# Two transformer-style blocks with attention, state-space, MoE and gated FFN layers

A Trainium2 kernel in Tile, and a series of changes to it. Each change is traced through the code, then its result is given.

The kernel keeps the activations `xs` as eight [128, 512] tiles and passes them through mixers, a mixture of experts, a gated feed-forward part (`ffn`) and a final gate (`ple`). Most projections go through `lin`, which takes weight blocks of up to 1024 columns, each split by `wload` into high and low float32r halves `wh` and `wl` and either popped from the list `first` or loaded on the spot, and accumulates three matmuls per 128 rows into a PSUM tile `ps`. `ahead` loads blocks early and queues them in `first`, which is a plain first-in, first-out Python list that carries no source names. The state-space tables are built piecewise by the generator `s5_setup`, stepped between projections of `ffn`, and pass through the DRAM tiles `k_d`, `w_d`, `v_d` and `tab_d` to `mixer3`. Semaphores and slots come from the framework's dependency tracking: a tile waits for the readers of the tile that held its slot before.

## The inputs

The reference program's inputs, by name, type and shape:

~~~text
x: float32 [1, 512, 1024]
c: float32 [1, 1024]
ada_w: float32 [2, 1024, 6144]
ada_b: float32 [2, 6144]
norm1_w: float32 [2, 1024]
norm2_w: float32 [2, 1024]
mix_w_in: float32 [1, 1024, 2048]
pool_w: float32 [1, 4, 128, 128]
pool_scale: float32 [1, 512]
rel_bias: float32 [1, 8, 513]
mix_w_out: float32 [1, 1024, 1024]
ssm_w_in: float32 [1, 1024, 6176]
ssm_conv_w: float32 [1, 4, 4096]
ssm_conv_b: float32 [1, 4096]
ssm_dt_bias: float32 [1, 32]
ssm_A_log: float32 [1, 32]
ssm_D: float32 [1, 32]
ssm_norm_w: float32 [1, 2048]
ssm_w_out: float32 [1, 2048, 1024]
moe_w_group: float32 [2, 1024, 4]
moe_b_group: float32 [2, 4]
moe_w_expert: float32 [2, 1024, 4, 8]
moe_b_expert: float32 [2, 4, 8]
moe_w1: float32 [2, 32, 1024, 128]
moe_w3: float32 [2, 32, 1024, 128]
moe_w2: float32 [2, 32, 128, 1024]
final_norm_w: float32 [1024]
p_2: float32 [2, 1, 512, 256]
norm_mix_2: float32 [2, 1024]
norm_ffn_2: float32 [2, 1024]
ev_w_in_2: float32 [1, 1024, 2568]
ev_b_fgate_2: float32 [1, 8]
ev_q_norm_2: float32 [1, 64]
ev_k_norm_2: float32 [1, 64]
ev_v_norm_2: float32 [1, 512]
ev_w_spatial_2: float32 [1, 4, 128, 128]
ev_b_spatial_2: float32 [1, 4, 128]
ev_w_out_2: float32 [1, 1024, 1024]
od_a_re_2: float32 [1, 64, 64]
od_a_im_2: float32 [1, 64, 64]
od_log_dt_2: float32 [1, 64]
od_b_re_2: float32 [1, 64, 64, 16]
od_b_im_2: float32 [1, 64, 64, 16]
od_c_re_2: float32 [1, 64, 16, 64]
od_c_im_2: float32 [1, 64, 16, 64]
od_d_2: float32 [1, 1024]
od_w_glu_2: float32 [1, 1024, 2048]
ffn_w_up_2: float32 [2, 1024, 5632]
ffn_conv_w_2: float32 [2, 3, 5632]
ffn_conv_b_2: float32 [2, 5632]
ffn_w_down_2: float32 [2, 2816, 1024]
ple_w_proj_2: float32 [2, 256, 1024]
ple_w_gate_2: float32 [2, 1024, 1024]
~~~

## The kernel

This version passes the check below. Parts that the changes do not touch are left out, as marked.

~~~python
import math
from contextlib import ExitStack
import numpy as np
import concourse.bass as bass
import concourse.tile as tile
from concourse import mybir
F32 = mybir.dt.float32
F32R = mybir.dt.float32r
I32 = mybir.dt.int32
AF = mybir.ActivationFunctionType
ALU = mybir.AluOpType
PSUM = bass.MemoryType.PSUM
DRAM = bass.MemoryType.DRAM
ADD, MUL, SUB, MAX, MIN = ALU.add, ALU.mult, ALU.subtract, ALU.max, ALU.min
T = 512
EPS = 1e-6
CAP = 128
MOE_W = 4
ENG = [mybir.EngineType.PE, mybir.EngineType.DVE, mybir.EngineType.Activation, mybir.EngineType.Pool]
def _pack(w):
    k, n = w.shape
    return np.ascontiguousarray(
        w.reshape(k // 128, 128, n // 128, 128).transpose(2, 1, 0, 3)).reshape(n // 128, 128, k)
def _pack_tail(w):
    k, n = w.shape
    return np.ascontiguousarray(w.reshape(k // 128, 128, n).transpose(1, 0, 2)).reshape(128, k // 128 * n)
def _col(v):
    return v.reshape(-1, 128).T
def _padcol(v):
    return np.concatenate([v.reshape(-1, 1), np.zeros((128 - v.size, 1), np.float32)])
_COLS = {}
def layout(i):
# ... lines 33 to 36 left out
    def col(name, m):
        nonlocal at
        _COLS[name] = (at, m.shape[1])
        at += m.shape[1]
        cols.append(m)
# ... lines 42 to 61 left out
    col("qg", np.tile(f["ev_q_norm_2"][0], 2).reshape(128, 1))
    col("kg", np.tile(f["ev_k_norm_2"][0], 2).reshape(128, 1))
# ... lines 64 to 95 left out
    def pair(v):
        return v.reshape((32, 2, 64) + v.shape[2:]).transpose((1, 2, 0) + tuple(range(3, v.ndim + 1)))
# ... lines 98 to 106 left out
def build(tc, A, out, dbg=None, upto=None, cap=CAP):
    with ExitStack() as ctx:
        _build(ctx, tc, A, out, dbg or {}, upto, cap)
def _build(ctx, tc, A, out, dbg, upto, cap):
    nc = tc.nc
    V, S, G, PE = nc.vector, nc.scalar, nc.gpsimd, nc.tensor
    def pool(stack, name, **kw):
        return stack.enter_context(tc.tile_pool(name=name, bufs=1, reuse_waits="tile", **kw))
# ... lines 115 to 119 left out
    def tl(p, shape, tag, bufs=1, dt=F32):
        return p.tile(list(shape), dt, name=tag, tag=tag, bufs=bufs)
    def f_(tag="f", bufs=8, n=T):
        return tl(fp, [128, n], tag, bufs)
    phase = {}
    def ps_(tag="ps", bufs=3):
        return tl(pp if tag in ("ps", "pm") else phase["px"], [128, T], tag, bufs)
    def dump(name, aps):
        if name in dbg:
            for c, ap in enumerate(aps):
                nc.sync.dma_start(dbg[name][c], ap)
    cols = tl(cp, A["cols"].shape, "cols")
    nc.scalar.dma_start(cols, A["cols"])
    def C(name, j=0, n=1):
        o = _COLS[name][0]
        return cols[:, o + j:o + j + n]
# ... lines 136 to 163 left out
    def split(src, hi, lo, scale=None):
        if scale is None:
            S.activation(hi, src, AF.Copy)
            V.tensor_tensor(lo, src, hi.bitcast(F32), op=SUB)
        else:
            S.activation(hi, src, AF.Copy, scale=scale)
            V.scalar_tensor_tensor(lo, src, scale, hi.bitcast(F32), op0=MUL, op1=SUB)
    def hl(p, bufs, src=None, scale=None):
        hi = tl(p, [128, T], "hi", bufs, F32R)
        lo = tl(p, [128, T], "lo", bufs, F32R)
        if src is not None:
            split(src, hi, lo, scale)
        return hi, lo
    def wload(src, n, parts=1):
        w = tl(wp, [128, 1024], "w", 3)
        nc.sync.dma_start(w[:, :n] if parts == 1 else w[:, :n].rearrange("p (a k) -> p a k", a=parts), src)
        wh = tl(wp, [128, 1024], "wh", 2, F32R)
        wl = tl(wp, [128, 1024], "wl", 2, F32R)
        split(w[:, :n], wh[:, :n], wl[:, :n])
        return wh, wl
    first = []
    def ahead(*srcs):
        first.extend(wload(*s) for s in srcs)
    def lin(src, acts, m=128, ps=None):
        if ps is None:
            ps = ps_()
        nk = len(acts)
        k = 0
        while k < nk:
            n = min(8, nk - k)
            wh, wl = first.pop(0) if first else wload(src[:, k * m:(k + n) * m], n * m)
            for j in range(n):
                h, l = acts[k + j]
                a, b = wh[:, j * m:(j + 1) * m], wl[:, j * m:(j + 1) * m]
                last = k + j == nk - 1
                PE.matmul(ps[:m], a, h, start=(k + j == 0), stop=False)
                PE.matmul(ps[:m], a, l, start=False, stop=False)
                PE.matmul(ps[:m], b, h, start=False, stop=last)
            k += n
        return ps
    def newton(v, n, tag):
        i = tl(fp, [128, n], tag + "i", 2, I32)
        V.tensor_scalar(i, v.bitcast(I32), 1, None, op0=ALU.logical_shift_right)
        y = tl(fp, [128, n], tag + "y", 2)
        V.tensor_scalar(y.bitcast(I32), i, -1.0, float(0x5f3759df), op0=MUL, op1=ADD)
        t = tl(fp, [128, n], tag + "t", 2)
        for _ in range(3):
            V.tensor_tensor(t, y, y, op=MUL)
            V.scalar_tensor_tensor(t, t, -0.5, v, op0=MUL, op1=MUL)
            V.scalar_tensor_tensor(y, t, 1.5, y, op0=ADD, op1=MUL)
        return y
    def sumsq(srcs, scale=None):
        acc = f_("acc", 1)
        for c, x in enumerate(srcs):
            q = acc if c == 0 else f_()
            if scale is None:
                S.activation(q, x, AF.Square)
            else:
                S.activation(q, x, AF.Square, scale=scale[:, c:c + 1])
            if c:
                V.tensor_tensor(acc, acc, q, op=ADD)
        st = ps_("pm", 2)
        for i in range(4):
            PE.matmul(st[:, i:i + 1], acc[:, i * 128:(i + 1) * 128], ones[:, 0:1], start=True, stop=True)
        return st
    def rstd_of(st, n=1024.0, eps=EPS, w=4, tag="rs"):
        v = tl(fp, [128, w], tag + "v", 2)
        V.tensor_scalar(v, st[:, :w], 1.0 / n, eps, op0=MUL, op1=ADD)
        return newton(v, w, tag)
    def bcast(y, tag="rb", bufs=1, p_=None):
        p = ps_("pm", 2)
        for i in range(4):
            PE.transpose(p[:, i * 128:(i + 1) * 128], y[:, i:i + 1].to_broadcast([128, 128]), ident)
        if tag is None:
            return p
        r = tl(p_ or fp, [128, T], tag, bufs)
        S.activation(r, p, AF.Copy)
        return r
    cact = tl(cp, [128, 8], "cact")
    S.activation(cact, C("c", 0, 8), AF.Silu)
    mods = [tl(cp, [128, 48], f"mod{l}") for l in range(2)]
    def modulate(l, seg, st):
        o = slice(seg * 8, seg * 8 + 8)
        V.tensor_tensor(mods[l][:, o], st[:, :8], C(f"ada_b{l}", seg * 8, 8), op=ADD)
        if seg in (1, 4):
            n = C(f"n1_{l}", 0, 8) if seg == 1 else C(f"n2_{l}", 0, 8)
            V.scalar_tensor_tensor(mods[l][:, o], mods[l][:, o], 1.0, n, op0=ADD, op1=MUL)
    def ada(l, seg, eng, p, bufs=2, lag=0):
        acc = tl(p, [128, 1024], "acc" + ("v" if eng is V else "g"), bufs // 8 or 1)
        for k in range(8):
            w = tl(p, [128, 1024], "aw", bufs)
            nc.sync.dma_start(w, A["ada_w"][l, k * 128:(k + 1) * 128, seg * 1024:(seg + 1) * 1024])
            if k == 0:
                eng.tensor_scalar(acc, w, cact[:, 0:1], 1.0, op0=MUL, op1=MUL)
# ... lines 258 to 285 left out
    def chain(*gens):
        for g in gens:
            yield from g
    def step(g, n=1):
        for _ in range(n):
            next(g, None)
    def drain(g):
        for _ in g:
            pass
    def mod(l, seg, c):
        return mods[l][:, seg * 8 + c:seg * 8 + c + 1]
    def norm_mod(l, p, bufs, rb=None):
        if rb is None:
            rb = bcast(rstd_of(sumsq(xs)))
        acts = []
        for c in range(8):
            t = f_()
            V.scalar_tensor_tensor(t, xs[c], mod(l, 1, c), rb, op0=MUL, op1=MUL)
            h, lo = hl(p, bufs)
            S.activation(h, t, AF.Identity, bias=mod(l, 0, c))
            V.scalar_tensor_tensor(lo, t, mod(l, 0, c), h.bitcast(F32), op0=ADD, op1=SUB)
            acts.append((h, lo))
        return acts
    def residual(l, seg, c, ps):
        V.scalar_tensor_tensor(xs[c], ps, mod(l, seg, c), xs[c], op0=MUL, op1=ADD)
    def v_rows(vT, vt, c):
        p = ps_("pm", 2)
        for j in range(4):
            PE.transpose(p[:, j * 128:(j + 1) * 128], vT[:, j * 128:(j + 1) * 128], ident)
        V.tensor_copy(vt[:, :, c * 128:(c + 1) * 128], p.rearrange("p (j f) -> p j f", j=4))
    def attend(ap, c, qT, kT, vt, biases, o):
        def values(i, pts):
            for j in range(i + 1):
                for h in range(2):
                    f = (2 * c + h) * 64
                    PE.matmul(o[64 * h:64 * h + 64, i * 128:(i + 1) * 128], vt[:, j, f:f + 64],
                              pts[h][:, j * 128:(j + 1) * 128], start=(j == 0), stop=(j == i))
# ... lines 323 to 351 left out
    def mixer0(rb):
        with ExitStack() as st:
# ... lines 354 to 366 left out
            def pooled(g):
                ps = ps_()
                PE.matmul(ps, pw[:, g], ys[g], start=True, stop=True)
                mixed[g] = hl(op, 12, ps, C("psc", g))
            for g in range(4):
                w = 2 << g
                u = f_()
                S.activation(u, lin(A["w_mi"][g], acts), AF.Copy)
                cur = u
                for e in range(g + 1):
# ... lines 377 to 391 left out
            for c in range(4):
                lq = lin(A["w_mi"][4 + c], acts)
                if c == 0:
                    pooled(2)
                    pooled(3)
                q = tl(ap, [128, T], "q", 2)
                S.activation(q, lq, AF.Copy, scale=0.125)
                k = tl(ap, [128, T], "k", 2)
                S.activation(k, lin(A["w_mi"][8 + c], acts), AF.Copy)
                v = f_()
                S.activation(v, lin(A["w_mi"][12 + c], acts), AF.Copy)
                v_rows(v, vt, c)
                o = ps_("po", 1)
                bs = []
                for h in (2 * c, 2 * c + 1):
                    b = tl(ap, [128, T], "bias", 2)
                    nc.sync.dma_start(b[:, :448], A["rel"][h][:, :448])
                    nc.sync.dma_start(b[64:, 448:], A["rel"][h][64:, 448:])
                    V.memset(b[0:64, 448:512], -1e30)
                    bs.append(lambda i, b=b: [(0, 128 * (i + 1), b[:, 384 - 128 * i:])])
                attend(ap, c, q, k, vt, bs, o)
                step(av, 6)
                step(ag, 4)
                mixed[4 + c] = hl(op, 12, o)
            dump("mixed", [m[0].bitcast(F32) for m in mixed])
            for n in range(8):
                step(av, 2)
                step(ag, 2)
                residual(0, 2, n, lin(A["w_mo"][n], mixed))
            drain(av)
            drain(ag)
        dump("xm0", xs)
    desc = tl(cp, [128, 8], "desc")
    G.iota(desc, pattern=[[-1, 8]], base=8, channel_multiplier=0, allow_small_or_imprecise_dtypes=True)
    io = tl(cp, [128, 128], "io")
    G.iota(io, pattern=[[1, 128]], base=0, channel_multiplier=0, allow_small_or_imprecise_dtypes=True)
    tok = tl(cp, [128, 4], "tok")
    G.iota(tok, pattern=[[128, 4]], base=0, channel_multiplier=1, allow_small_or_imprecise_dtypes=True)
    srows = tl(dp, [512, 1024], "srows")
    srows2 = tl(dp, [1024, 1024], "srows2")
    pp_d = tl(dp, [2, 8, 128, T], "pp_d")
    def ple_proj(l, p):
        hi = tl(p, [128, 1024], "wh", 1, F32R)
        lo = tl(p, [128, 1024], "wl", 1, F32R)
        for k in range(2):
            t = f_()
            nc.sync.dma_start(t, A["p"][l][:, k])
            split(t, hi[:, k * T:(k + 1) * T], lo[:, k * T:(k + 1) * T])
        acts = [(hi[:, k * T:(k + 1) * T], lo[:, k * T:(k + 1) * T]) for k in range(2)]
        for n in range(8):
# ... lines 442 to 444 left out
            t = f_()
            S.activation(t, lin(A[f"w_pp{l}"][n], acts), AF.Copy, scale=0.5)
            nc.sync.dma_start(pp_d[l, n], t)
            yield
    def moe(l, mp):
        with ExitStack() as st:
# ... lines 451 to 457 left out
            h2 = [yT[c // 4].rearrange("p c t -> p (c t)")[:, c % 4 * T:(c % 4 + 1) * T] for c in range(8)]
            rb = bcast(rstd_of(sumsq(xs)))
            wr = tl(ep, [128, 8, 64], "wr")
            nc.scalar.dma_start(wr, A["w_r"][l])
            br = tl(ep, [128, 36], "br")
            nc.scalar.dma_start(br, A["b_r"][l].partition_broadcast(128))
            lp = ps_("pa", 2)
            for c in range(8):
                t = f_()
                V.scalar_tensor_tensor(t, xs[c], mod(l, 4, c), rb, op0=MUL, op1=MUL)
                S.activation(h2[c], t, AF.Identity, bias=mod(l, 3, c))
                o = c % 2 * 64
# ... lines 470 to 479 left out
            def b3(a, n):
                return a[:, :, None].to_broadcast([128, 4, n])
            def first_max(v, n, tag):
                m = tl(ep, [128, 4], tag + "m")
                V.tensor_reduce(m, v, axis=mybir.AxisListType.X, op=MAX)
                o = tl(ep, [128, 4, n], tag + "o")
                V.tensor_tensor(o, v, b3(m, n), op=ALU.is_ge)
                d = desc[:, 8 - n:][:, None, :].to_broadcast([128, 4, n])
                V.tensor_tensor(o, o, d, op=MUL)
                k = tl(ep, [128, 4], tag + "k")
                V.tensor_reduce(k, o, axis=mybir.AxisListType.X, op=MAX)
                V.tensor_tensor(o, o, b3(k, n), op=ALU.is_equal)
                return m, o
# ... lines 493 to 563 left out
            P = tl(ep, [128, 8, 128], "hh", 2, F32R).bitcast(F32)
            V.tensor_tensor(P, io[:, None, :].to_broadcast([128, 8, 128]), pf[:, :, None].to_broadcast([128, 8, 128]),
                            op=ALU.is_equal)
            Q = tl(ep, [128, 2, 4, 8], "Q")
# ... lines 568 to 598 left out
            def weights(src):
                ws = [tl(mp, [128, 1024], "we", MOE_W) for _ in range(2)] + [tl(wp, [128, 1024], "w", 3)]
                for n in range(3):
                    nc.sync.dma_start(ws[n], src[:, n * 1024:(n + 1) * 1024])
                return ws
            def second(w2, hd, v):
                for q in range(2):
                    p = ps_()
                    for c in range(4):
                        PE.matmul(p[:, c * 128:(c + 1) * 128], w2[:, (4 * q + c) * 128:(4 * q + c + 1) * 128], hd,
                                  start=True, stop=True)
                    o = yT[q][:, :, bass.ds(v, 128)]
                    pv = p.rearrange("p (c t) -> p c t", c=4)
                    if q:
                        S.activation(o, pv, AF.Copy)
                    else:
                        V.tensor_copy(o, pv)
            def place(w, e):
                return nc.values_load(ow[0:1, w, e], engines=ENG, min_val=0, max_val=1024)
            def begin(e):
                v = place(0, slice(e, e + 1))
                ws = weights(A["w_ex"][l, e])
                hh = tl(ep, [128, 8, 128], "hh", 2, F32R)
                hl_ = tl(ep, [128, 8, 128], "hl", 2, F32R)
                win = hT[:, :, bass.ds(v, 128)]
                S.activation(hh, win, AF.Copy)
                G.tensor_tensor(hl_, win, hh.bitcast(F32), op=SUB)
                return ws, v, hh, hl_
            turn = [0]
            def halves(w):
                p, n = (ep, 1) if turn[0] % 3 == 2 else (wp, 2)
                turn[0] += 1
                wh = tl(p, [128, 1024], "wh", n, F32R)
                wl = tl(p, [128, 1024], "wl", n, F32R)
                split(w, wh, wl)
                return wh, wl
            def turned(hd):
                p = ps_("pm", 2)
                PE.transpose(p[:, 0:128], hd, ident)
                ht = tl(ep, [128, 128], "ht", 2)
                S.activation(ht, p[:, 0:128], AF.Copy)
                return ht
# ... lines 641 to 722 left out
    def mixer1(upto):
        with ExitStack() as st:
# ... lines 725 to 757 left out
            def conv(ci, bufs):
                ps = lin(A["w_si"][16 + ci], acts)
                c = tl(ap, [128, T], "cv", bufs)
                S.activation(c, ps, AF.Identity, scale=hw[:, 3, ci:ci + 1], bias=hw[:, 4, ci:ci + 1])
                for d in (1, 2, 3):
                    V.scalar_tensor_tensor(c[:, d:], ps[:, :T - d], hw[:, 3 - d, ci:ci + 1], c[:, d:], op0=MUL, op1=ADD)
                t = f_()
                S.activation(t, c, AF.Tanh)
                V.scalar_tensor_tensor(c, t, 1.0, c, op0=ADD, op1=MUL)
                return c
# ... lines 768 to 770 left out
            for g in range(8):
# ... lines 772 to 775 left out
                X = [conv(2 * g + j, 4) for j in range(2)]
# ... lines 777 to 796 left out
                for i in range(4):
# ... lines 798 to 802 left out
                    M = tl(ap, [128, 4, 128], "M", 1)
# ... lines 804 to 813 left out
                    for rr in ((0, 1), (2, 3)):
                        for r in rr:
                            PE.matmul(o[r], xd[:, i, r], M[:, r], start=True, stop=(i == 0))
                        if i:
                            for r in rr:
                                PE.matmul(o[r], prev[:, r], cs[:, r], start=False, stop=True)
                    if i < 3:
                        xe = tl(ap, [128, 4, 64], "xe", 1)
                        V.tensor_tensor(xe, xd[:, i], de[:, i][:, :, None].to_broadcast([128, 4, 64]), op=MUL)
                        sp = ps_("pa", 1)
                        PE.matmul(sp[:, :256], Br[:, i], xe.rearrange("p r d -> p (r d)"), start=True, stop=True)
                        spv = sp[:, :256].rearrange("p (r d) -> p r d", r=4)
                        nx = tl(ap, [128, 4, 64], "st", 2)
                        if i == 0:
                            V.tensor_copy(nx, spv)
                        else:
                            V.tensor_tensor(nx, prev, dl[:, i][:, :, None].to_broadcast([128, 4, 64]), op=MUL)
                            V.tensor_tensor(nx, nx, spv, op=ADD)
                        prev = nx
                gs = []
                for j in range(2):
                    c = 2 * g + j
                    y = tl(ap, [128, T], "y", 2)
                    V.scalar_tensor_tensor(y, X[j], C("sD", c), yp[j], op0=MUL, op1=ADD)
                    zp = lin(A["w_si"][c], acts)
                    t = f_()
                    S.activation(t, zp, AF.Tanh, scale=0.5)
                    V.scalar_tensor_tensor(t, t, 1.0, zp, op0=ADD, op1=MUL)
                    V.tensor_tensor(y, y, t, op=MUL)
                    gs.append(y)
                rb = bcast(rstd_of(sumsq(gs), 256.0, 4 * EPS), None)
                for j in range(2):
                    V.scalar_tensor_tensor(gs[j], gs[j], C("snw", 2 * g + j), rb, op0=MUL, op1=MUL)
                    outs.append(hl(op, 10, gs[j]))
                step(ag, 5)
                if g % 4 == 3:
                    if g == 7:
                        drain(ag)
                    for n in range(8):
                        residual(1, 2, n, lin(A["w_so"][n][:, 1024 * (g // 4):], outs))
                    outs = []
        dump("xm1", xs)
    k_d = tl(dp, [64, 16, 240], "k_d")
    t_d = tl(dp, [8, 16, 64, 128], "t_d")
    w_d = tl(dp, [128, 32, 2, 128], "w_d")
    v_d = tl(dp, [128, 32, 2, 128], "v_d")
    tab_d = tl(dp, [128, 3, 32, 64], "tab_d")
    u_d = tl(dp, [64, 16, 8, 64], "u_d")
    y_d = tl(dp, [64, 16, 8, 64], "y_d")
    def s5_factors(op, ap):
        od = tl(ap, [128, 3, 32], "od")
        nc.scalar.dma_start(od, A["od_s"])
        lr, li = od[:, 0], od[:, 1]
        def n_(tag, shape=(128, 32), p=ap):
            return tl(p, shape, tag)
        def tt(o, a, b, op):
            V.tensor_tensor(o, a, b, op=op)
        ki = tl(ap, [128, 32], "s_ki", 1, I32)
        kf, q, q2 = n_("s_kf"), n_("s_q"), n_("s_q2")
        def reduce(r, unit, parts):
            V.tensor_scalar(ki, r, 1.0 / unit, None, op0=MUL)
            V.tensor_copy(kf, ki)
            for c in parts:
                V.scalar_tensor_tensor(r, kf, -c, r, op0=MUL, op1=ADD)
        def series(o, z, cs):
            V.tensor_scalar(o, z, cs[-1], cs[-2], op0=MUL, op1=ADD)
            for c in cs[-3::-1]:
                V.tensor_tensor(o, o, z, op=MUL)
                V.tensor_scalar(o, o, c, None, op0=ADD)
        def exp_of(o, z):
            V.tensor_scalar(z, z, -87.0, 88.0, op0=MAX, op1=MIN)
            reduce(z, math.log(2.0), (0.693359375, -2.1219444e-4))
            series(o, z, [1.0 / math.factorial(n) for n in range(11)])
            V.tensor_scalar(ki, kf, 127.0, 8388608.0, op0=ADD, op1=MUL)
            V.tensor_tensor(o, o, ki.bitcast(F32), op=MUL)
# ... lines 889 to 952 left out
        for c in range(8):
            nc.scalar.dma_start(k_d.rearrange("g c m -> (g c) m")[c * 128:(c + 1) * 128, 0:112], z)
        return pw, uc, us, mag, cr, ci
    def s5_setup(ap, pw, uc, us, mag, cr, ci):
        def tt(o, a, b, op):
            G.tensor_tensor(o, a, b, op=op)
        for q in range(8):
            gq = slice(4 * q, 4 * q + 4)
            om = tl(ap, [128, 4, 4, 16], "s_om", 2)
            G.dma_start(om, A["od_m"][:, :, gq])
            x = tl(ap, [128, 4, 9, 16], "s_x")
            def cmul(re, im, pr, pi_, mr, mi, x, nmi=None):
                tt(re, pr, mr, MUL)
                tt(x, pi_, mi, MUL)
                tt(re, re, x, SUB)
                tt(im, pr, mi if nmi is None else nmi, MUL)
                tt(x, pi_, mr, MUL)
                tt(im, im, x, ADD if nmi is None else SUB)
            def wide(a, shape):
                return a[:, :, :, None].to_broadcast(shape)
            bb = tl(ap, [128, 2, 4, 16], "s_bb", 2)
            xb = tl(ap, [128, 4, 16], "s_xb")
            csh = [128, 4, 16]
            cmul(bb[:, 0], bb[:, 1], cr[:, gq, None].to_broadcast(csh), ci[:, gq, None].to_broadcast(csh),
                 om[:, 0], om[:, 1], xb)
            gsh, vsh = [128, 4, 8, 16], [128, 4, 9, 16]
            gr, gi_ = tl(ap, gsh, "s_gr", 2), tl(ap, gsh, "s_gi", 2)
            cmul(gr, gi_, wide(pw[:, gq, 0:8, 0], gsh), wide(pw[:, gq, 0:8, 1], gsh),
                 bb[:, 0, :, None, :].to_broadcast(gsh), bb[:, 1, :, None, :].to_broadcast(gsh), x[:, :, 0:8])
            vr, vi = tl(ap, vsh, "s_vr", 2), tl(ap, vsh, "s_vi", 2)
            G.tensor_scalar(xb, om[:, 3], -1.0, 0.0, op0=MUL, op1=ADD)
            cmul(vr, vi, wide(pw[:, gq, :, 0], vsh), wide(pw[:, gq, :, 1], vsh),
                 om[:, 2, :, None, :].to_broadcast(vsh), om[:, 3, :, None, :].to_broadcast(vsh), x,
                 xb[:, :, None, :].to_broadcast(vsh))
            for a, v in ((0, vr), (1, vi)):
                G.dma_start(v_d[:, gq, a].rearrange("p g (m c) -> p g m c", c=16), v[:, :, 1:9])
            tb = tl(ap, [128, 3, 4, 64], "s_tab")
# ... lines 990 to 998 left out
            G.memset(tb[:, 2, :, 0:1], 0.0)
            G.dma_start(tab_d[:, :, gq], tb)
            yield
            for h in range(2):
                p = ps_("pm", 2)
                for g in range(2):
                    for a, m in ((0, gr), (1, gi_)):
                        PE.transpose(p[:, (2 * g + a) * 128:(2 * g + a + 1) * 128],
                                     m[:, 2 * h + g].rearrange("p l c -> p (l c)"), ident)
                w = tl(ap, [128, 2, 2, 128], "s_w", 1)
                S.activation(w.rearrange("p g a m -> p (g a m)"), p, AF.Copy)
                g0 = 4 * q + 2 * h
                for l in range(8):
                    nc.scalar.dma_start(w_d[16 * (7 - l):16 * (7 - l) + 16, g0:g0 + 2], w[16 * l:16 * l + 16])
            for ab in range(2):
                pr = slice(64 * ab, 64 * ab + 64)
                p = ps_("pm", 2)
                for e in range(4):
                    o = p[:16, e * 128:(e + 1) * 128]
                    PE.matmul(o, bb[pr, 0, e], vr[pr, e, 0:8].rearrange("p m c -> p (m c)"), start=True, stop=False)
                    PE.matmul(o, bb[pr, 1, e], vi[pr, e, 0:8].rearrange("p m c -> p (m c)"), start=False, stop=True)
                k = tl(ap, [16, 4, 128], "s_k", 1)
                S.activation(k.rearrange("p g m -> p (g m)"), p[:16], AF.Copy)
                g0 = 8 * q + ab
                nc.scalar.dma_start(k_d[g0:g0 + 7:2, :, 112:240].rearrange("g c m -> c g m"), k)
            yield
        for t in range(8):
            nc.scalar.dma_start(t_d[t], k_d[:, :, 112 - 16 * t:240 - 16 * t].rearrange("g c m -> c g m"))
    def mixer3():
        with ExitStack() as st:
            phase["px"] = pool(st, "px3", space=PSUM)
            ap = pool(st, "mix3")
            hp = pool(st, "h3")
            bp = pool(st, "s5")
            rb = bcast(rstd_of(sumsq(xs)))
            us, U, acts = [], [], []
            for c in range(8):
                u = tl(ap, [128, 8, 64], f"u{c}")
                V.scalar_tensor_tensor(u.rearrange("p t j -> p j t"), xs[c].rearrange("p (j t) -> p j t", t=8),
                                       C("nm_1", c), rb.rearrange("p (j t) -> p j t", t=8), op0=MUL, op1=MUL)
                nc.sync.dma_start(u_d[8 * c:8 * c + 8].rearrange("g c t j -> (g c) (t j)"), u.rearrange("p t j -> p (t j)"))
                us.append(u)
                if c % 2:
                    q = c // 2
                    x = tl(bp, [128, 16, 64], f"U{q}")
                    for t in range(8):
                        (nc.scalar if t % 2 else nc.sync).dma_start(x[16 * t:16 * t + 16], u_d[16 * q:16 * q + 16, :, t].rearrange("g c j -> c g j"))
                    U.append(x)
            def states(q):
                w = tl(bp, [128, 8, 2, 128], "w5", 4)
                G.dma_start(w, w_d[:, 8 * q:8 * q + 8])
                tb = tl(bp, [128, 3, 8, 64], "tab", 2)
                G.dma_start(tb, tab_d[:, :, 8 * q:8 * q + 8])
                s = []
                for a in range(2):
                    p = ps_()
                    for e in range(8):
                        for ab in range(2):
                            PE.matmul(p[64 * ab:64 * ab + 64, e * 64:e * 64 + 64], w[:, e, a, 64 * ab:64 * ab + 64],
                                      U[q][:, 2 * e + ab], start=True, stop=True)
                    s.append(p)
                tr, ti, rr = (tb[:, i].rearrange("p g j -> p (g j)") for i in range(3))
                X = tl(bp, [128, 2, 8, 64], "X", 2)
                V.memset(X[:, :, :, 0:1], 0.0)
                b, m = [], []
                for a in range(2):
                    b.append(tl(bp, [128, T], f"b{a}", 2))
                    m.append(tl(bp, [128, T], f"m{a}", 1))
                    V.tensor_tensor(b[a], s[a], tr, op=MUL)
                    V.tensor_tensor(m[a], s[1 - a], ti, op=MUL)
                    V.tensor_tensor(b[a], b[a], m[a], op=SUB if a else ADD)
                    V.tensor_tensor_scan(b[a], rr, b[a], 0.0, op0=MUL, op1=ADD)
                for a in range(2):
                    o = X[:, a, :, 1:]
                    v = [y.rearrange("p (g j) -> p g j", g=8)[:, :, :63] for y in (b[0], b[1], m[a])]
                    V.tensor_tensor(o, v[a], tb[:, 0, :, :63], op=MUL)
                    V.tensor_tensor(v[2], v[1 - a], tb[:, 1, :, :63], op=MUL)
                    V.tensor_tensor(o, o, v[2], op=ADD if a else SUB)
                return X
            def outputs(q, X):
                tm = tl(bp, [128, 16, 128], "w5", 4)
                G.dma_start(tm, t_d[:, :, 16 * q:16 * q + 16].rearrange("t c g m -> (t c) g m"))
                v = tl(bp, [128, 8, 2, 128], "w5", 4)
                G.dma_start(v, v_d[:, 8 * q:8 * q + 8])
                for ab in range(2):
                    pr = slice(64 * ab, 64 * ab + 64)
                    p = ps_("py", 2)
                    for e in range(8):
                        o = p[:, e * 64:e * 64 + 64]
                        PE.matmul(o, tm[:, 2 * e + ab], U[q][:, 2 * e + ab], start=True, stop=False)
                        for a in range(2):
                            PE.matmul(o, v[pr, e, a], X[pr, a, e], start=False, stop=(a == 1))
                    y = tl(bp, [128, T], "y5", 2)
                    S.activation(y, p, AF.Copy)
                    g0 = 16 * q + ab
                    for t in range(8):
                        (nc.scalar if t % 2 else nc.sync).dma_start(
                            y_d[g0:g0 + 15:2, :, t].rearrange("g c j -> c g j"),
                            y[16 * t:16 * t + 16].rearrange("p (g j) -> p g j", g=8))
                for c in (2 * q, 2 * q + 1):
                    y = f_()
                    nc.sync.dma_start(y, y_d[8 * c:8 * c + 8].rearrange("g c t j -> (g c) (t j)"))
                    V.scalar_tensor_tensor(y, us[c].rearrange("p t j -> p (t j)"), C("sd", c), y, op0=MUL, op1=ADD)
                    if "s5" in dbg:
                        nc.sync.dma_start(dbg["s5"][c], y)
                    S.activation(y, y, AF.Gelu_apprx_tanh)
                    acts.append(hl(hp, 8, y))
            X = [states(0)]
            for q in range(4):
                if q < 3:
                    X.append(states(q + 1))
                outputs(q, X[q])
            for n in range(8):
                pa = lin(A["w_gl"][n], acts)
                pb = lin(A["w_gl"][8 + n], acts)
                t = f_()
                S.activation(t, pb, AF.Tanh, scale=0.5)
                V.scalar_tensor_tensor(t, t, 1.0, pa, op0=ADD, op1=MUL)
                xv = xs[n].rearrange("p (j t) -> p j t", t=8)
                V.scalar_tensor_tensor(xv, t.rearrange("p (t j) -> p j t", t=8), 0.5, xv, op0=MUL, op1=ADD)
        dump("b2m1", xs)
    nck_d = tl(dp, [8, T], "nck_d")
    def mixer2(sp):
        with ExitStack() as st:
            phase["px"] = pool(st, "px2", space=PSUM)
            hp = pool(st, "h2")
            ap = pool(st, "mix2")
            ahead((A["w_et"], 64), (A["w_ei"][8], 1024))
            s1 = sumsq(xs)
            r1 = rstd_of(s1, tag="ra")
# ... lines 1129 to 1139 left out
            rb1 = bcast(r1)
            rb = bcast(r12, "rb2", 1, ap)
            for c in range(8):
                V.tensor_tensor(xs[c], xs[c], rb1, op=MUL)
            dump("xf", xs)
            fps = lin(A["w_et"], acts, m=8)
            with ExitStack() as s2:
                lp = pool(s2, "lse2")
                fg = tl(lp, [8, T], "fg")
                V.tensor_tensor(fg, fps[:8], rb[:8], op=MUL)
                V.tensor_scalar(fg, fg, C("bfg")[:8], None, op0=ADD)
                l1 = log1pexp(fg, 8, lp, "ls")
# ... lines 1152 to 1159 left out
            V.scalar_tensor_tensor(gk, C("kg"), 0.125, C("qg"), op0=MUL, op1=MUL)
            mixed = [None] * 8
            for c in range(4):
                qk = []
                st_ = ps_("pm", 2)
                for a in range(2):
                    t = tl(ap, [128, T], "qk", 3)
# ... lines 1167 to 1185 left out
                v = f_()
                V.tensor_tensor(v, lin(A["w_ei"][16 + c], acts), rb, op=MUL)
                v_rows(v, vt, c)
                o = ps_("po", 1)
                bs = []
                for h in (2 * c, 2 * c + 1):
# ... lines 1192 to 1196 left out
                    def bias(i, b=b, bd=bd):
                        r = [(0, 128 * i, b[:, :128 * i])] if i else []
                        return r + [(128 * i, 128 * (i + 1), bd[:, i])]
                    bs.append(bias)
                attend(ap, c, qk[0], qk[1], vt, bs, o)
                mixed[4 + c] = hl(hp, 12, o)
            ws = tl(ap, [128, 4, 128], "ws")
            nc.scalar.dma_start(ws, A["w_sp"])
# ... lines 1205 to 1208 left out
            for g in range(4):
                v = f_()
                V.tensor_tensor(v, lin(A["w_ei"][4 + g], acts), rb, op=MUL)
                S.activation(v, v, AF.Gelu_apprx_tanh)
                p = ps_("pm", 2)
                for i in range(4):
                    PE.transpose(p[:, i * 128:(i + 1) * 128], v[:, i * 128:(i + 1) * 128], ident)
# ... lines 1216 to 1220 left out
                r = rstd_of(s_, 128.0, EPS, 4, "rg")
                vr = f_()
                V.tensor_tensor(vr.rearrange("p (i c) -> p i c", i=4), p.rearrange("p (i c) -> p i c", i=4),
                                r[:, :, None].to_broadcast([128, 4, 128]), op=MUL)
                u = f_()
                V.tensor_tensor(u, lin(A["w_ei"][g], acts), rb, op=MUL)
                S.activation(u, u, AF.Gelu_apprx_tanh)
                sv = ps_("pa", 2)
                for i in range(4):
                    PE.matmul(sv[:, i * 128:(i + 1) * 128], vr[:, i * 128:(i + 1) * 128], ws[:, g], start=True, stop=True)
                y = tl(ap, [128, T], "gy", 2)
                V.scalar_tensor_tensor(y.rearrange("p (i t) -> p i t", i=4), sv.rearrange("p (i t) -> p i t", i=4),
                                       C("vg", g), bs[:, g:g + 1].to_broadcast([128, 4, 128]), op0=MUL, op1=ADD)
                V.tensor_tensor(y, y, u, op=MUL)
                mixed[g] = hl(hp, 12, y)
            s5f = s5_factors(sp, ap)
            for n in range(8):
                p = lin(A["w_eo"][n], mixed)
                V.tensor_tensor(xs[n], xs[n], p, op=ADD)
        dump("b2m0", xs)
        return s5f
    def ffn(l, s5f=None):
        with ExitStack() as st:
            hp = pool(st, f"hf{l}")
            op = pool(st, f"of{l}")
            ap = pool(st, f"ff{l}")
            ahead((A[f"w_fu{l}"][0], 1024), (A[f"w_fu{l}"][22], 1024))
            acts = [hl(hp, 8, xs[c], C(f"nf_{l}", c)) for c in range(8)]
            rb = bcast(rstd_of(sumsq(xs)))
            sg = s5_setup(pool(st, "s5set"), *s5f) if l == 0 else iter(())
            for half in range(2):
                act = []
                for j in range(11 * half, 11 * half + 11):
                    hc = []
                    for a in range(2):
                        n = 22 * a + j
                        t = f_()
                        V.tensor_tensor(t, lin(A[f"w_fu{l}"][n], acts), rb, op=MUL)
                        c = tl(ap, [128, T], "hc", 3)
                        S.activation(c, t, AF.Identity, scale=C(f"fw{l}2", n), bias=C(f"fb{l}", n))
                        for d in (1, 2):
                            V.scalar_tensor_tensor(c[:, d:], t[:, :T - d], C(f"fw{l}{2 - d}", n), c[:, d:],
                                                   op0=MUL, op1=ADD)
                        hc.append(c)
                    S.activation(hc[0], hc[0], AF.Silu)
                    V.tensor_tensor(hc[0], hc[0], hc[1], op=MUL)
                    act.append(hl(op, 14, hc[0]))
                    if j % 3 == 0:
                        step(sg)
                    if j % 3 == 2 or j == 21:
                        step(sg)
                for n in range(8):
                    p = lin(A[f"w_fd{l}"][n][:, 1408 * half:], act)
                    V.tensor_tensor(xs[n], xs[n], p, op=ADD)
            drain(sg)
        dump(f"b2f{l}", xs)
    def ple(l):
        with ExitStack() as st:
            hp = pool(st, f"hp{l}")
            pr = [tl(hp, [128, T], f"pp{n}") for n in range(8)]
            for n in range(8):
                nc.sync.dma_start(pr[n], pp_d[l, n])
            hq = pool(st, f"hq{l}")
            acts = [hl(hq, 8, xs[c]) for c in range(8)]
            rb = bcast(rstd_of(sumsq(xs)))
            for n in range(8):
                t = f_()
                V.tensor_tensor(t, lin(A[f"w_pg{l}"][n], acts), rb, op=MUL)
                S.activation(t, t, AF.Tanh, scale=0.5)
                V.scalar_tensor_tensor(t, t, 1.0, pr[n], op0=ADD, op1=MUL)
                V.tensor_tensor(xs[n], xs[n], t, op=ADD)
        dump(f"b2p{l}", xs)
    with ExitStack() as b1:
        with ExitStack() as st:
            p = pool(st, "ada")
            rb = bcast(rstd_of(sumsq(xs)))
            ada_now(0, 1, p)
            ada_now(0, 0, p)
        with ExitStack() as st:
            mp = pool(st, "moew")
            mixer0(rb)
            if upto == "xm0":
                return
# ... lines 1304 to 1328 left out
    for c in range(8):
        nc.sync.dma_start(out[c], xs[c])
def kernel(**inputs):
    import concourse.bacc as bacc
    from concourse.bass_utils import run_bass_kernel_spmd
    nc = bacc.Bacc("TRN2", target_bir_lowering=False, num_devices=1)
    arrays, aps = {}, {}
    for name, a in layout(inputs).items():
        arrays[f"in_{name}_dram"] = a
        aps[name] = nc.dram_tensor(f"in_{name}_dram", a.shape, mybir.dt.from_np(a.dtype), kind="ExternalInput").ap()
    out = nc.dram_tensor("out_0_dram", (8, 128, T), F32, kind="ExternalOutput").ap()
# ... lines 1340 to 1345 left out
~~~

## The check

Each version is built for the chip and then run in the instruction-level simulator with its race detector on. The run must end, and the outputs must be finite and agree with the reference within bounds. A version can fail by a data race (a PSUM bank conflict among them), a semaphore race, a deadlock, NaN or inf, wrong values, a read of memory that it has not written, or a refusal by the build. The simulator fills memory that was never written with NaN and refuses most reads of bytes that still belong to an earlier tile. Tile gives a tile its slot at its first write; tiles of one tag take their slots in the order in which the code first writes them, while other ready work may be reordered; a deadlock over slots is found when the kernel is built.

## Change 1, to the kernel above

~~~diff
--- before.py
+++ after.py
@@ -970,7 +970,9 @@
                 tt(im, im, x, ADD if nmi is None else SUB)
             def wide(a, shape):
                 return a[:, :, :, None].to_broadcast(shape)
-            bb = tl(ap, [128, 2, 4, 16], "s_bb", 2)
+            bf = tl(ap, [128, 144], "s_bb", 2)
+            G.memset(bf[:, 128:], 0.0)
+            bb = bf[:, 0:128].rearrange("p (a e c) -> p a e c", a=2, e=4)
             xb = tl(ap, [128, 4, 16], "s_xb")
             csh = [128, 4, 16]
             cmul(bb[:, 0], bb[:, 1], cr[:, gq, None].to_broadcast(csh), ci[:, gq, None].to_broadcast(csh),
@@ -1010,17 +1012,19 @@
                 g0 = 4 * q + 2 * h
                 for l in range(8):
                     nc.scalar.dma_start(w_d[16 * (7 - l):16 * (7 - l) + 16, g0:g0 + 2], w[16 * l:16 * l + 16])
+            p = ps_("pm", 2)
             for ab in range(2):
                 pr = slice(64 * ab, 64 * ab + 64)
-                p = ps_("pm", 2)
-                for e in range(4):
-                    o = p[:16, e * 128:(e + 1) * 128]
-                    PE.matmul(o, bb[pr, 0, e], vr[pr, e, 0:8].rearrange("p m c -> p (m c)"), start=True, stop=False)
-                    PE.matmul(o, bb[pr, 1, e], vi[pr, e, 0:8].rearrange("p m c -> p (m c)"), start=False, stop=True)
-                k = tl(ap, [16, 4, 128], "s_k", 1)
-                S.activation(k.rearrange("p g m -> p (g m)"), p[:16], AF.Copy)
-                g0 = 8 * q + ab
-                nc.scalar.dma_start(k_d[g0:g0 + 7:2, :, 112:240].rearrange("g c m -> c g m"), k)
+                for a, m in ((0, vr), (1, vi)):
+                    for e in range(4):
+                        PE.matmul(p[32 * e:32 * e + 32, ab * 128:(ab + 1) * 128],
+                                  bf[pr, (4 * a + e) * 16:(4 * a + e) * 16 + 32],
+                                  m[pr, e, 0:8].rearrange("p m c -> p (m c)"), start=(a == 0), stop=(a == 1))
+            k = tl(ap, [128, 2, 128], "s_k", 1)
+            S.activation(k.rearrange("p g m -> p (g m)"), p[:, 0:256], AF.Copy)
+            for e in range(4):
+                g0 = 8 * q + 2 * e
+                nc.scalar.dma_start(k_d[g0:g0 + 2, :, 112:240].rearrange("g c m -> c g m"), k[32 * e:32 * e + 16])
             yield
         for t in range(8):
             nc.scalar.dma_start(t_d[t], k_d[:, :, 112 - 16 * t:240 - 16 * t].rearrange("g c m -> c g m"))
~~~

The change pads `bb` into `bf` and computes each `k_d` block with 32-column matmuls at four partition offsets, both `ab` halves sharing one PSUM tile `p`. Two things are to be checked: whether the matmuls of the two `pr` row halves may write the same bank and partitions of `p` as ordered, and whether every 32-column window of `bf` reads only written bytes.

`p = ps_("pm", 2)` now stands above the `ab` loop, so one [128, 512] fp32 tile, a single 2 KiB bank, receives all sixteen matmuls. With `ab` 0 the operands start at partition 0 and `p[32 * e:32 * e + 32, 0:128]` is written. With `ab` 1 they start at partition 64 and columns 128 to 255 of the same partitions are written. The Trainium skill, "PSUM — Partial Sum Buffer", forbids two row tiles of one tiling mode to write one bank and quadrant at the same time.

The `ab` 0 matmul with `vi` and `e` 0 writes partitions 0 to 31. Four matmuls later the `ab` 1 matmul with `vr` and `e` 0 writes them again. Earlier matmuls have already waited for `bf` and `vr`, and `S.activation` reads `p` only after both halves, so no wait stands between. Per "TensorE: Matmul & The Clock Gate" of the Trainium skill, matmuls of different row groups overlap, so issue order does not separate them.

The windows of `bf` hold: the last covers columns 112 to 143, `cmul` writes 0 to 127 and `G.memset` the rest. The two row halves race in `p`.

Verdict: it fails with a data race.

Result: the version failed with a data race.

~~~text
PsumBankConflict: PSUM bank conflict (core 0): PE WRITE(pm_15566) and the earlier PE WRITE(pm_15566) both use PSUM bank 0, partitions 0-31, and nothing orders them: the earlier instruction is PE instruction #6779 and engine PE is only synchronized with PE instructions through #6768. PSUM collision: two Tensor Engine matmuls from different row tiles (stationary operands at SBUF partitions 0 and 64, tiling mode 64x32) write the same PSUM bank quadrant (partitions 0-31 and 0-31) without ordering. The PE array runs different row tiles of one tiling mode concurrently; on trn2 this is NRT error 1004 (PSUM_COLLISION) at 4 or more fp32 columns per matmul and silently wrong sums at 1-2 columns. Order the two with a semaphore wait, or put them on different banks. (neuron-cc's scheduler fences such pairs, in a pass concourse does not run; Tile serializes the accesses to each PSUM bank.)
[cut]
~~~

## Change 2, to the kernel above

This one passes the check and is taken as given; a later change starts from it.

~~~diff
--- before.py
+++ after.py
@@ -970,7 +970,9 @@
                 tt(im, im, x, ADD if nmi is None else SUB)
             def wide(a, shape):
                 return a[:, :, :, None].to_broadcast(shape)
-            bb = tl(ap, [128, 2, 4, 16], "s_bb", 2)
+            bf = tl(ap, [128, 144], "s_bb", 2)
+            G.memset(bf[:, 128:], 0.0)
+            bb = bf[:, 0:128].rearrange("p (a e c) -> p a e c", a=2, e=4)
             xb = tl(ap, [128, 4, 16], "s_xb")
             csh = [128, 4, 16]
             cmul(bb[:, 0], bb[:, 1], cr[:, gq, None].to_broadcast(csh), ci[:, gq, None].to_broadcast(csh),
@@ -1010,17 +1012,19 @@
                 g0 = 4 * q + 2 * h
                 for l in range(8):
                     nc.scalar.dma_start(w_d[16 * (7 - l):16 * (7 - l) + 16, g0:g0 + 2], w[16 * l:16 * l + 16])
+            k = tl(ap, [128, 2, 128], "s_k", 1)
             for ab in range(2):
+                p = ps_("pm", 2)
                 pr = slice(64 * ab, 64 * ab + 64)
-                p = ps_("pm", 2)
-                for e in range(4):
-                    o = p[:16, e * 128:(e + 1) * 128]
-                    PE.matmul(o, bb[pr, 0, e], vr[pr, e, 0:8].rearrange("p m c -> p (m c)"), start=True, stop=False)
-                    PE.matmul(o, bb[pr, 1, e], vi[pr, e, 0:8].rearrange("p m c -> p (m c)"), start=False, stop=True)
-                k = tl(ap, [16, 4, 128], "s_k", 1)
-                S.activation(k.rearrange("p g m -> p (g m)"), p[:16], AF.Copy)
-                g0 = 8 * q + ab
-                nc.scalar.dma_start(k_d[g0:g0 + 7:2, :, 112:240].rearrange("g c m -> c g m"), k)
+                for a, m in ((0, vr), (1, vi)):
+                    for e in range(4):
+                        PE.matmul(p[32 * e:32 * e + 32, 0:128],
+                                  bf[pr, (4 * a + e) * 16:(4 * a + e) * 16 + 32],
+                                  m[pr, e, 0:8].rearrange("p m c -> p (m c)"), start=(a == 0), stop=(a == 1))
+                S.activation(k[:, ab], p[:, 0:128], AF.Copy)
+            for e in range(4):
+                g0 = 8 * q + 2 * e
+                nc.scalar.dma_start(k_d[g0:g0 + 2, :, 112:240].rearrange("g c m -> c g m"), k[32 * e:32 * e + 16])
             yield
         for t in range(8):
             nc.scalar.dma_start(t_d[t], k_d[:, :, 112 - 16 * t:240 - 16 * t].rearrange("g c m -> c g m"))
~~~

## Change 3, on top of change 2

This one passes the check and is taken as given; later changes start from it.

~~~diff
--- before.py
+++ after.py
@@ -201,6 +201,13 @@
                 PE.matmul(ps[:m], b, h, start=False, stop=last)
             k += n
         return ps
+    def each(srcs, acts):
+        for i, s in enumerate(srcs):
+            p = lin(s, acts)
+            if i + 1 < len(srcs):
+                n = min(1024, srcs[i + 1].shape[-1])
+                ahead((srcs[i + 1][:, :n], n))
+            yield i, p
     def newton(v, n, tag):
         i = tl(fp, [128, n], tag + "i", 2, I32)
         V.tensor_scalar(i, v.bitcast(I32), 1, None, op0=ALU.logical_shift_right)
@@ -414,10 +421,10 @@
                 step(ag, 4)
                 mixed[4 + c] = hl(op, 12, o)
             dump("mixed", [m[0].bitcast(F32) for m in mixed])
-            for n in range(8):
+            for n, p in each([A["w_mo"][n] for n in range(8)], mixed):
                 step(av, 2)
                 step(ag, 2)
-                residual(0, 2, n, lin(A["w_mo"][n], mixed))
+                residual(0, 2, n, p)
             drain(av)
             drain(ag)
         dump("xm0", xs)
@@ -849,12 +856,12 @@
                 if g % 4 == 3:
                     if g == 7:
                         drain(ag)
-                    for n in range(8):
-                        residual(1, 2, n, lin(A["w_so"][n][:, 1024 * (g // 4):], outs))
+                    o = 1024 * (g // 4)
+                    for n, p in each([A["w_so"][n][:, o:o + 1024] for n in range(8)], outs):
+                        residual(1, 2, n, p)
                     outs = []
         dump("xm1", xs)
     k_d = tl(dp, [64, 16, 240], "k_d")
-    t_d = tl(dp, [8, 16, 64, 128], "t_d")
     w_d = tl(dp, [128, 32, 2, 128], "w_d")
     v_d = tl(dp, [128, 32, 2, 128], "v_d")
     tab_d = tl(dp, [128, 3, 32, 64], "tab_d")
@@ -1010,8 +1017,7 @@
                 w = tl(ap, [128, 2, 2, 128], "s_w", 1)
                 S.activation(w.rearrange("p g a m -> p (g a m)"), p, AF.Copy)
                 g0 = 4 * q + 2 * h
-                for l in range(8):
-                    nc.scalar.dma_start(w_d[16 * (7 - l):16 * (7 - l) + 16, g0:g0 + 2], w[16 * l:16 * l + 16])
+                nc.scalar.dma_start(w_d[:, g0:g0 + 2], w)
             k = tl(ap, [128, 2, 128], "s_k", 1)
             for ab in range(2):
                 p = ps_("pm", 2)
@@ -1026,8 +1032,6 @@
                 g0 = 8 * q + 2 * e
                 nc.scalar.dma_start(k_d[g0:g0 + 2, :, 112:240].rearrange("g c m -> c g m"), k[32 * e:32 * e + 16])
             yield
-        for t in range(8):
-            nc.scalar.dma_start(t_d[t], k_d[:, :, 112 - 16 * t:240 - 16 * t].rearrange("g c m -> c g m"))
     def mixer3():
         with ExitStack() as st:
             phase["px"] = pool(st, "px3", space=PSUM)
@@ -1046,7 +1050,8 @@
                     q = c // 2
                     x = tl(bp, [128, 16, 64], f"U{q}")
                     for t in range(8):
-                        (nc.scalar if t % 2 else nc.sync).dma_start(x[16 * t:16 * t + 16], u_d[16 * q:16 * q + 16, :, t].rearrange("g c j -> c g j"))
+                        (nc.scalar if t % 2 else nc.sync).dma_start(
+                            x[16 * t:16 * t + 16], u_d[16 * q:16 * q + 16, :, 7 - t].rearrange("g c j -> c g j"))
                     U.append(x)
             def states(q):
                 w = tl(bp, [128, 8, 2, 128], "w5", 4)
@@ -1081,7 +1086,9 @@
                 return X
             def outputs(q, X):
                 tm = tl(bp, [128, 16, 128], "w5", 4)
-                G.dma_start(tm, t_d[:, :, 16 * q:16 * q + 16].rearrange("t c g m -> (t c) g m"))
+                for t in range(8):
+                    G.dma_start(tm[16 * t:16 * t + 16],
+                                k_d[16 * q:16 * q + 16, :, 16 * t:16 * t + 128].rearrange("g c m -> c g m"))
                 v = tl(bp, [128, 8, 2, 128], "w5", 4)
                 G.dma_start(v, v_d[:, 8 * q:8 * q + 8])
                 for ab in range(2):
@@ -1112,9 +1119,9 @@
                 if q < 3:
                     X.append(states(q + 1))
                 outputs(q, X[q])
+            gl = each([A["w_gl"][8 * a + n] for n in range(8) for a in range(2)], acts)
             for n in range(8):
-                pa = lin(A["w_gl"][n], acts)
-                pb = lin(A["w_gl"][8 + n], acts)
+                pa, pb = next(gl)[1], next(gl)[1]
                 t = f_()
                 S.activation(t, pb, AF.Tanh, scale=0.5)
                 V.scalar_tensor_tensor(t, t, 1.0, pa, op0=ADD, op1=MUL)
@@ -1238,8 +1245,7 @@
                 V.tensor_tensor(y, y, u, op=MUL)
                 mixed[g] = hl(hp, 12, y)
             s5f = s5_factors(sp, ap)
-            for n in range(8):
-                p = lin(A["w_eo"][n], mixed)
+            for n, p in each([A["w_eo"][n] for n in range(8)], mixed):
                 V.tensor_tensor(xs[n], xs[n], p, op=ADD)
         dump("b2m0", xs)
         return s5f
@@ -1248,7 +1254,7 @@
             hp = pool(st, f"hf{l}")
             op = pool(st, f"of{l}")
             ap = pool(st, f"ff{l}")
-            ahead((A[f"w_fu{l}"][0], 1024), (A[f"w_fu{l}"][22], 1024))
+            ahead((A[f"w_fu{l}"][0], 1024))
             acts = [hl(hp, 8, xs[c], C(f"nf_{l}", c)) for c in range(8)]
             rb = bcast(rstd_of(sumsq(xs)))
             sg = s5_setup(pool(st, "s5set"), *s5f) if l == 0 else iter(())
@@ -1273,8 +1279,7 @@
                         step(sg)
                     if j % 3 == 2 or j == 21:
                         step(sg)
-                for n in range(8):
-                    p = lin(A[f"w_fd{l}"][n][:, 1408 * half:], act)
+                for n, p in each([A[f"w_fd{l}"][n][:, 1408 * half:1408 * half + 1408] for n in range(8)], act):
                     V.tensor_tensor(xs[n], xs[n], p, op=ADD)
             drain(sg)
         dump(f"b2f{l}", xs)
@@ -1285,11 +1290,12 @@
             for n in range(8):
                 nc.sync.dma_start(pr[n], pp_d[l, n])
             hq = pool(st, f"hq{l}")
+            ahead((A[f"w_pg{l}"][0], 1024))
             acts = [hl(hq, 8, xs[c]) for c in range(8)]
             rb = bcast(rstd_of(sumsq(xs)))
-            for n in range(8):
+            for n, p in each([A[f"w_pg{l}"][n] for n in range(8)], acts):
                 t = f_()
-                V.tensor_tensor(t, lin(A[f"w_pg{l}"][n], acts), rb, op=MUL)
+                V.tensor_tensor(t, p, rb, op=MUL)
                 S.activation(t, t, AF.Tanh, scale=0.5)
                 V.scalar_tensor_tensor(t, t, 1.0, pr[n], op0=ADD, op1=MUL)
                 V.tensor_tensor(xs[n], xs[n], t, op=ADD)
~~~

## Change 4, on top of change 3

~~~diff
--- before.py
+++ after.py
@@ -1260,12 +1260,13 @@
             sg = s5_setup(pool(st, "s5set"), *s5f) if l == 0 else iter(())
             for half in range(2):
                 act = []
+                up = each([A[f"w_fu{l}"][22 * a + j] for j in range(11 * half, 11 * half + 11) for a in range(2)], acts)
                 for j in range(11 * half, 11 * half + 11):
                     hc = []
                     for a in range(2):
                         n = 22 * a + j
                         t = f_()
-                        V.tensor_tensor(t, lin(A[f"w_fu{l}"][n], acts), rb, op=MUL)
+                        V.tensor_tensor(t, next(up)[1], rb, op=MUL)
                         c = tl(ap, [128, T], "hc", 3)
                         S.activation(c, t, AF.Identity, scale=C(f"fw{l}2", n), bias=C(f"fb{l}", n))
                         for d in (1, 2):
@@ -1279,7 +1280,8 @@
                         step(sg)
                     if j % 3 == 2 or j == 21:
                         step(sg)
-                for n, p in each([A[f"w_fd{l}"][n][:, 1408 * half:1408 * half + 1408] for n in range(8)], act):
+                for n in range(8):
+                    p = lin(A[f"w_fd{l}"][n][:, 1408 * half:], act)
                     V.tensor_tensor(xs[n], xs[n], p, op=ADD)
             drain(sg)
         dump(f"b2f{l}", xs)
@@ -1290,12 +1292,11 @@
             for n in range(8):
                 nc.sync.dma_start(pr[n], pp_d[l, n])
             hq = pool(st, f"hq{l}")
-            ahead((A[f"w_pg{l}"][0], 1024))
             acts = [hl(hq, 8, xs[c]) for c in range(8)]
             rb = bcast(rstd_of(sumsq(xs)))
-            for n, p in each([A[f"w_pg{l}"][n] for n in range(8)], acts):
+            for n in range(8):
                 t = f_()
-                V.tensor_tensor(t, p, rb, op=MUL)
+                V.tensor_tensor(t, lin(A[f"w_pg{l}"][n], acts), rb, op=MUL)
                 S.activation(t, t, AF.Tanh, scale=0.5)
                 V.scalar_tensor_tensor(t, t, 1.0, pr[n], op0=ADD, op1=MUL)
                 V.tensor_tensor(xs[n], xs[n], t, op=ADD)
~~~

The change runs the `w_fu` projections of `ffn` through one `each` generator per half and returns the `w_fd` and `w_pg` projections to plain `lin` calls. Two things are to be checked: whether the source order in `up` matches both `n` and the entry that `ahead` left in `first`, and whether `first` is empty when the plain `lin` calls of `w_fd` and `w_pg` begin.

The comprehension in `up` runs `j` outside and `a` inside, as the loops that form `n = 22 * a + j` do: 0, 22, 1, 23 and so on. `acts` has eight entries, so each `lin` makes one chunk of 1024 columns and pops at most once. The opening `ahead` leaves only `w_fu` 0 in `first`. The first `next(up)` pops it, then `each` pushes block 22, which the second call pops. Every later push is likewise met by the `lin` of the same source. With one block being read and one queued, the two slots of `wh` and `wl` suffice.

`each` pushes only if `i + 1 < len(srcs)`, so 22 sources give 21 pushes. The first half has 1 + 21 pushes against 22 pops. The second half starts empty, loads `w_fu` 11 through `wload`, and has 21 against 21.

The `w_fd` calls therefore load both chunks, 8 and 3 acts wide, from their own slice and push nothing. `ffn` returns with `first` empty, and `ple`, whose `ahead` is gone, loads every `w_pg` block itself.

Verdict: it passes the check.

Result: the version passed the check.

## Change 5, on top of change 3

~~~diff
--- before.py
+++ after.py
@@ -421,10 +421,10 @@
                 step(ag, 4)
                 mixed[4 + c] = hl(op, 12, o)
             dump("mixed", [m[0].bitcast(F32) for m in mixed])
-            for n, p in each([A["w_mo"][n] for n in range(8)], mixed):
+            for n in range(8):
                 step(av, 2)
                 step(ag, 2)
-                residual(0, 2, n, p)
+                residual(0, 2, n, lin(A["w_mo"][n], mixed))
             drain(av)
             drain(ag)
         dump("xm0", xs)
@@ -856,9 +856,8 @@
                 if g % 4 == 3:
                     if g == 7:
                         drain(ag)
-                    o = 1024 * (g // 4)
-                    for n, p in each([A["w_so"][n][:, o:o + 1024] for n in range(8)], outs):
-                        residual(1, 2, n, p)
+                    for n in range(8):
+                        residual(1, 2, n, lin(A["w_so"][n][:, 1024 * (g // 4):], outs))
                     outs = []
         dump("xm1", xs)
     k_d = tl(dp, [64, 16, 240], "k_d")
@@ -1260,12 +1259,13 @@
             sg = s5_setup(pool(st, "s5set"), *s5f) if l == 0 else iter(())
             for half in range(2):
                 act = []
+                up = each([A[f"w_fu{l}"][22 * a + j] for j in range(11 * half, 11 * half + 11) for a in range(2)], acts)
                 for j in range(11 * half, 11 * half + 11):
                     hc = []
                     for a in range(2):
                         n = 22 * a + j
                         t = f_()
-                        V.tensor_tensor(t, lin(A[f"w_fu{l}"][n], acts), rb, op=MUL)
+                        V.tensor_tensor(t, next(up)[1], rb, op=MUL)
                         c = tl(ap, [128, T], "hc", 3)
                         S.activation(c, t, AF.Identity, scale=C(f"fw{l}2", n), bias=C(f"fb{l}", n))
                         for d in (1, 2):
~~~

The change returns the `w_mo` and `w_so` projections to plain `lin` calls and runs the `w_fu` projections of `ffn` through `each`. Two things are to be checked: whether each `next(up)` consumes the weights of column `n`, starting from the entry that `ahead` put in `first`, and whether the slots of `w`, `wh` and `wl` free up in the order in which prefetches and `lin` calls write them.

The sources of `up` are listed with `j` outside and `a` inside, the nesting that computes `n = 22 * a + j`. Eight `acts` make one chunk per `lin`, hence one pop. `first` holds `w_fu` 0 when `next(up)` is called first; that call pops it and pushes 22, the second pops 22 and pushes 1, and so on. The 22nd source pushes nothing. The loop over `w_fd` pushes seven blocks and pops seven, so the second half finds `first` empty and loads `w_fu` 11 itself.

`w` has three slots, `wh` and `wl` two each, and `split` reads `w` directly after its load. Block 0 takes one `wh` slot and block 22 the other. Block 1 reuses the slot of block 0, which the 24 matmuls of the first `lin` free; they are written before that block. In the `w_fd` loop the popped chunk, the loaded chunk of three acts and the next prefetch alternate the same way, behind 24 and 9 matmuls.

Each slot is thus waited on only for readers that stand earlier in the code, in the order of writing, so no circle can close. The plain `w_mo` and `w_so` calls push nothing.

Verdict: it passes the check.

Result: the version passed the check.

## Change 6, on top of change 3

~~~diff
--- before.py
+++ after.py
@@ -1119,9 +1119,9 @@
                 if q < 3:
                     X.append(states(q + 1))
                 outputs(q, X[q])
-            gl = each([A["w_gl"][8 * a + n] for n in range(8) for a in range(2)], acts)
             for n in range(8):
-                pa, pb = next(gl)[1], next(gl)[1]
+                pa = lin(A["w_gl"][n], acts)
+                pb = lin(A["w_gl"][8 + n], acts)
                 t = f_()
                 S.activation(t, pb, AF.Tanh, scale=0.5)
                 V.scalar_tensor_tensor(t, t, 1.0, pa, op0=ADD, op1=MUL)
@@ -1245,7 +1245,8 @@
                 V.tensor_tensor(y, y, u, op=MUL)
                 mixed[g] = hl(hp, 12, y)
             s5f = s5_factors(sp, ap)
-            for n, p in each([A["w_eo"][n] for n in range(8)], mixed):
+            for n in range(8):
+                p = lin(A["w_eo"][n], mixed)
                 V.tensor_tensor(xs[n], xs[n], p, op=ADD)
         dump("b2m0", xs)
         return s5f
@@ -1260,12 +1261,13 @@
             sg = s5_setup(pool(st, "s5set"), *s5f) if l == 0 else iter(())
             for half in range(2):
                 act = []
+                up = each([A[f"w_fu{l}"][22 * a + j] for j in range(11 * half, 11 * half + 11) for a in range(2)], acts)
                 for j in range(11 * half, 11 * half + 11):
                     hc = []
                     for a in range(2):
                         n = 22 * a + j
                         t = f_()
-                        V.tensor_tensor(t, lin(A[f"w_fu{l}"][n], acts), rb, op=MUL)
+                        V.tensor_tensor(t, next(up)[1], rb, op=MUL)
                         c = tl(ap, [128, T], "hc", 3)
                         S.activation(c, t, AF.Identity, scale=C(f"fw{l}2", n), bias=C(f"fb{l}", n))
                         for d in (1, 2):
~~~

The change returns the `w_gl` and `w_eo` projections to plain `lin` calls and runs the `w_fu` projections of `ffn` through `each`. Two things are to be checked: whether `first` is empty where `up` hands over to the `each` over `w_fd` and back in the next half, and whether `step(sg)`, run between two `next(up)` calls, leaves `first` and the prefetched `wh` and `wl` undisturbed.

In the first half `first` receives one block from the opening `ahead` and 21 from `each`, since the last of 22 sources pushes none. The 22 `lin` calls, one chunk each for eight `acts`, pop 22. The `each` over `w_fd` so starts on an empty list: its first `lin` loads chunks of 1024 and 384 columns itself. Later ones pop the 1024 columns pushed for them and, with the list empty again, load the other 384. Seven pushes meet seven pops. The second half loads `w_fu` 11 itself and has 21 of each.

At `step(sg)` at most one block waits in `first`. `s5_setup` allocates its operands under `s_` tags from the pool `s5set`, takes PSUM under "pm", and calls `PE.transpose` and `PE.matmul` directly. The queued `wh` and `wl` lie in `wp`, and the matmuls that read them belong to the next `lin`, so their slots stay held. `lin` accumulates under "ps", apart from "pm".

The plain `w_eo` and `w_gl` calls push nothing, so `ffn` still opens with `w_fu` 0 at the head of `first`.

Verdict: it passes the check.

Result: the version passed the check.

## Change 7, on top of change 3

~~~diff
--- before.py
+++ after.py
@@ -1254,18 +1254,19 @@
             hp = pool(st, f"hf{l}")
             op = pool(st, f"of{l}")
             ap = pool(st, f"ff{l}")
-            ahead((A[f"w_fu{l}"][0], 1024))
+            ahead((A[f"w_fu{l}"][0], 1024), (A[f"w_fu{l}"][22], 1024))
             acts = [hl(hp, 8, xs[c], C(f"nf_{l}", c)) for c in range(8)]
             rb = bcast(rstd_of(sumsq(xs)))
             sg = s5_setup(pool(st, "s5set"), *s5f) if l == 0 else iter(())
             for half in range(2):
                 act = []
+                up = each([A[f"w_fu{l}"][22 * a + j] for j in range(11 * half, 11 * half + 11) for a in range(2)], acts)
                 for j in range(11 * half, 11 * half + 11):
                     hc = []
                     for a in range(2):
                         n = 22 * a + j
                         t = f_()
-                        V.tensor_tensor(t, lin(A[f"w_fu{l}"][n], acts), rb, op=MUL)
+                        V.tensor_tensor(t, next(up)[1], rb, op=MUL)
                         c = tl(ap, [128, T], "hc", 3)
                         S.activation(c, t, AF.Identity, scale=C(f"fw{l}2", n), bias=C(f"fb{l}", n))
                         for d in (1, 2):
~~~

The change runs the `w_fu` projections of `ffn` through `each` and has the opening `ahead` load two weight blocks, `w_fu` 0 and 22, instead of one. Two things are to be checked: whether the head of `first` is the block of the current source at every `lin` call that `up` makes, and whether the prefetched blocks outstanding at once fit the two slots of `wh` and `wl`.

The opening `ahead` leaves `first` as `w_fu` 0, 22. The first `next(up)` runs `lin` for source 0 and pops block 0. `each` knows only its own list and pushes source 22, so `first` is 22, 22. The second call pops the older 22, which is right, and pushes 1: `first` is 22, 1. The third `lin` is for `w_fu` 1 and pops the second copy of 22. `lin` reads `src` only when `first` is empty, so nothing corrects it.

From there each call multiplies with the block of the source before it: 23 with block 1, up to 32 with block 10. Block 32 stays behind, and the first `lin` over `w_fd` pops it as its first 1024 columns.

The slots hold. `first` never exceeds two entries, and in the first half each pushed block takes the `wh` and `wl` slots of the block just popped, once the 24 matmuls that read it are done; these stand earlier in the code. All bytes read are written, so `ffn` runs to its end with finite but wrong products.

Verdict: it gives wrong values.

Result: the version gave wrong values.

~~~text
output 0 (1, 512, 1024): relative error 4.211e-01 (under 2e-2 is asked for); farthest at (0, 375, 68): -1.7621928453445435 for 3.9416708946228027
~~~
